# A change to a kernel

A Trainium2 kernel in Tile. Each change is traced through the code before it is run; then its result is given, and at the end why.

## The inputs

From the reference program:

~~~python
D_MODEL = 1024
BATCH = 1
SEQ = 1024
DEPTH = 1
MEM_LEN = 256
MIX_WIDTH = D_MODEL // 2
N_BRANCH = 4
GDN_HEADS = 4
GDN_HEAD_DIM = MIX_WIDTH // GDN_HEADS
GDN_CHUNK = 64
GDN_CONV = 4
S5_GROUP = 16
S5_GROUPS = MIX_WIDTH // S5_GROUP
S5_STATE = 64
LRU_BLOCKS = 8
LRU_BLOCK = MIX_WIDTH // LRU_BLOCKS
LRU_CONV = 4
LRU_C = 8.0
SC_CONV = 3
XA_HEADS = 4
XA_HEAD_DIM = D_MODEL // XA_HEADS
D_FF = 128 * ((8 * D_MODEL // 3 + 127) // 128)
FFN_CONV = 3
EPS = 1e-6
IN_SIZES = (3 * MIX_WIDTH, MIX_WIDTH, 2 * GDN_HEADS, 2 * GDN_HEADS, MIX_WIDTH, MIX_WIDTH, MIX_WIDTH,
            MIX_WIDTH, MIX_WIDTH, MIX_WIDTH, N_BRANCH * D_MODEL)
IN_WIDTH = sum(IN_SIZES)
kernel_name = "hybrid_parallel_gated_bidir_encoder"
~~~

The reference program's inputs, by name, type and shape:

~~~text
x: float32 [1, 1024, 1024]
mem: float32 [1, 256, 1024]
mix_norm: float32 [1, 1024]
w_in: float32 [1, 1024, 9232]
gdn_conv: float32 [1, 4, 1536]
gdn_a_log: float32 [1, 2, 4]
gdn_dt_bias: float32 [1, 2, 4]
gdn_out_norm: float32 [1, 128]
s5_lambda_re: float32 [1, 2, 32, 64]
s5_lambda_im: float32 [1, 2, 32, 64]
s5_log_step: float32 [1, 2, 32]
s5_b_re: float32 [1, 2, 32, 64, 16]
s5_b_im: float32 [1, 2, 32, 64, 16]
s5_c_re: float32 [1, 2, 32, 16, 64]
s5_c_im: float32 [1, 2, 32, 16, 64]
s5_d: float32 [1, 512]
s5_glu_w: float32 [1, 512, 512]
s5_glu_b: float32 [1, 512]
lru_conv_w: float32 [1, 4, 512]
lru_conv_b: float32 [1, 512]
lru_gate_a_w: float32 [1, 2, 8, 64, 64]
lru_gate_a_b: float32 [1, 2, 512]
lru_gate_x_w: float32 [1, 2, 8, 64, 64]
lru_gate_x_b: float32 [1, 2, 512]
lru_lambda: float32 [1, 2, 512]
sc_conv: float32 [1, 3, 512]
w_branch: float32 [1, 4, 512, 1024]
w_mix_out: float32 [1, 1024, 1024]
xa_norm: float32 [1, 1024]
xa_mem_norm: float32 [1, 1024]
xa_w_q: float32 [1, 1024, 1024]
xa_w_kv: float32 [1, 1024, 2048]
xa_w_o: float32 [1, 1024, 1024]
ffn_norm: float32 [1, 1024]
ffn_w_up: float32 [1, 1024, 5632]
ffn_conv_w: float32 [1, 3, 5632]
ffn_conv_b: float32 [1, 5632]
ffn_w_down: float32 [1, 2816, 1024]
final_norm: float32 [1024]
~~~

## The kernel

This version passes the check below. Parts that the changes do not touch are left out, as marked.

~~~python
import math
from contextlib import ExitStack
from functools import partial
import numpy as np
import concourse.bass as bass
import concourse.tile as tile
from concourse import mybir
from concourse._compat import with_exitstack
F32 = mybir.dt.float32
F32R = mybir.dt.float32r
AF = mybir.ActivationFunctionType
ALU = mybir.AluOpType
# ... lines 13 to 15 left out
P = 128
S = 1024
D = 1024
KD = 8
NFF = 22
EPS = 1e-6
ADD, SUB, MUL, MAX, MIN = ALU.add, ALU.subtract, ALU.mult, ALU.max, ALU.min
# ... lines 23 to 35 left out
def _consts():
    r = np.arange(P)
    m, c = r[:, None], r[None, :]
    o = {"ident": m == c, "trif": m <= c, "trib": m >= c}
    o = {k: v.astype(np.float32) for k, v in o.items()}
    o["ntrif"], o["ntrib"] = -o["trif"], -o["trib"]
    o["negf"] = np.where(m <= c, 0.0, -1e30)
    o["negb"] = np.where(m >= c, 0.0, -1e30)
    off = []
    for d in range(2):
        a, b = (m, c) if d == 0 else (c, m)
        off.append((a // 64 == b // 64) & (a // 32 % 2 == 1) & (b // 32 % 2 == 0))
    o["off"] = np.concatenate(off, 1)
    c32 = np.arange(32)[None, :]
    o["ma"] = np.concatenate([m % 32 < c32, m % 32 > c32], 1)
    o["i32"] = m % 32 == c32
    o["half"] = np.concatenate([m // 32 % 2 == 0, m // 32 % 2 == 1], 1)
    return np.concatenate([np.asarray(o[n], np.float32).reshape(P, w) for n, w in _CST], 1)
# ... lines 54 to 56 left out
def _layout(i):
    f = lambda n: np.asarray(i[n])
    cols = lambda v: v.reshape(-1, P).T
    taps = lambda w: w.reshape(w.shape[0], -1, P).transpose(2, 1, 0).reshape(P, -1)
    rep = lambda v: np.broadcast_to(v.reshape(1, -1), (P, v.size))
    dp = lambda v: v.transpose(0, 2, 1).reshape(P, -1)
    v = {
# ... lines 64 to 66 left out
        "sconv": taps(f("sc_conv")[0]), "fconv": taps(f("ffn_conv_w")[0]), "fconvb": cols(f("ffn_conv_b")[0]),
        "glub": cols(f("s5_glu_b")[0]), "lab": cols(f("lru_gate_a_b")[0]), "lxb": cols(f("lru_gate_x_b")[0]),
        "llam": cols(f("lru_lambda")[0]), "alog": rep(f("gdn_a_log")[0]), "dtb": rep(f("gdn_dt_bias")[0]),
        "s5d": np.tile(f("s5_d")[0].reshape(32, 16).T, (8, 1)), "lre": dp(f("s5_lambda_re")[0]),
        "lim": dp(f("s5_lambda_im")[0]), "lst": np.repeat(f("s5_log_step")[0], 64, axis=0),
    }
    lst = f("s5_log_step")[0]
    v["lst"] = np.broadcast_to(lst[:, None, :], (2, 64, 32)).reshape(P, 32)
    w = f("w_in")[0]
    wm = np.concatenate([w[:, :2048], w[:, 2064:]], 1)
    lw = np.zeros((P, 4, 2, 2, P), np.float32)
# ... lines 78 to 82 left out
    sb = lambda n: f(n)[0].transpose(0, 2, 1, 3).reshape(P, 512)
    sc = lambda n: f(n)[0].transpose(0, 3, 1, 2).reshape(P, 512)
    rows = lambda x: x.reshape(-1, 8, P).transpose(2, 1, 0)
    a = {
        "x": rows(f("x")[0]), "mem": rows(f("mem")[0]), "vec": np.concatenate([v[n] for n, _ in _VEC], 1),
        "cst": _consts(), "wi": _blocks(wm), "wba": w[:, 2048:2064].reshape(8, P, 16).transpose(1, 0, 2),
        "s5p": np.stack([sb("s5_b_re"), sb("s5_b_im"), sc("s5_c_re"), sc("s5_c_im")], 1),
        "wglu": _blocks(f("s5_glu_w")[0]), "lw": lw.transpose(1, 0, 2, 3, 4),
        "wbr": np.stack([_blocks(f("w_branch")[0, m]) for m in range(4)]),
# ... lines 92 to 94 left out
    return {k: np.ascontiguousarray(x, dtype=np.float32) for k, x in a.items()}
QKV, Z, S5U, LX, LG, SB, SC, SX, GT = 0, 12, 16, 20, 24, 28, 32, 36, 40
class _K:
    def __init__(self, ctx, tc, a):
        self.tc, self.nc, self.a = tc, tc.nc, a
        nc = self.nc
        pool = lambda **k: ctx.enter_context(tc.tile_pool(**k))
        self.const = pool(name="const", bufs=1)
        self.wp = pool(name="wp", bufs=3)
        self.dram = pool(name="dram", bufs=1, space=DRAM)
        self.pp = pool(name="pp", bufs=2, space=PSUM)
        self.sm = pool(name="sm", bufs=4, space=PSUM)
# ... lines 107 to 115 left out
        self.th = self.dram.tile([32, P, S], F32, name="thd")
        self.yd = self.dram.tile([4, 4, P, S], F32, name="yd")
        self.lo = "pool"
    def v(self, name, i=0, n=1):
        o = _OFF[name] + i
        return self.vec[:, o:o + n]
    def split(self, hi, lo, src, eng=None):
        self.nc.scalar.activation(hi, src, AF.Copy)
        e = self.nc.gpsimd if (eng or self.lo) == "pool" else self.nc.vector
        e.tensor_tensor(lo, src, hi.bitcast(F32), SUB)
    def weights(self, src, kt=8, pool=None, step=4):
        pool = pool or self.wp
        def part(k, n):
            raw = pool.tile([P, step, P], F32, name="wr")[:, :n]
            wh = pool.tile([P, step, P], F32R, name="wh")[:, :n]
            wl = pool.tile([P, step, P], F32R, name="wl")[:, :n]
            self.nc.sync.dma_start(raw, src[:, k:k + n])
            self.split(wh, wl, raw)
            return wh, wl
        return [(lambda k=k: part(k, min(step, kt - k))) for k in range(0, kt, step)]
    def mm3(self, ps, parts, rh, rl, n=S):
        step = min(n, 512)
        nb = len(parts)
        k = -1
        for b, part in enumerate(parts):
            wh, wl = part()
            m = wh.shape[1]
            for i in range(m):
                k += 1
                for j, (w, r) in enumerate(((wh, rh), (wh, rl), (wl, rh))):
# ... lines 146 to 148 left out
                    if not last:
                        yield True
    def proj(self, src, rh, rl, kt=8, n=S, **kw):
        ps = self.pp.tile([P, S], F32, name="pp")[:, :n]
        yield from self.mm3(ps, self.weights(src, kt, **kw), rh, rl, n=n)
        return ps
    def run(self, gen):
        while True:
            try:
                next(gen)
            except StopIteration as e:
                return e.value
    def stt(self, out, in0, s, in1, op0, op1):
        self.nc.vector.scalar_tensor_tensor(out, in0, s, in1, op0, op1)
    def tt(self, out, a, b, op, eng=None):
        (eng or self.nc.vector).tensor_tensor(out, a, b, op)
    def ts(self, out, a, s1, s2, op0, op1=None, eng=None):
        e = eng or self.nc.vector
        if op1 is None:
            e.tensor_scalar(out, a, s1, None, op0)
        else:
            e.tensor_scalar(out, a, s1, s2, op0, op1)
    def conv(self, out, src, taps, left, bias=0.0):
        n = out.shape[-1]
        self.nc.scalar.activation(out, src, AF.Identity, bias=bias, scale=taps[:, left:left + 1])
        for j in range(taps.shape[-1]):
            s = j - left
            if s < 0:
                self.stt(out[:, -s:], src[:, :n + s], taps[:, j:j + 1], out[:, -s:], MUL, ADD)
            elif s > 0:
                self.stt(out[:, :n - s], src[:, s:], taps[:, j:j + 1], out[:, :n - s], MUL, ADD)
    def rows(self, pool, col, nt, gp=False):
        dg = pool.tile([P, 8, P], F32, name="dg", bufs=1)[:, :nt]
        self.tt(dg, self.ident.unsqueeze(1).to_broadcast([P, nt, P]), col.unsqueeze(2).to_broadcast([P, nt, P]), MUL,
# ... lines 183 to 185 left out
        for o in range(0, nt * P, 512):
# ... lines 187 to 189 left out
            out.append(ps)
# ... lines 191 to 196 left out
    def rstd(self, pool, ss, scale, eps):
        n = ss.shape[-1]
        r = pool.tile([P, 8], F32, name="rstd")[:, :n]
        self.ts(r, ss, scale, eps, MUL, ADD)
        self.nc.gpsimd.tensor_tensor(r, r, self.mhalf[:, :n], ALU.pow)
        return r
    def sumsq(self, pool, x, n, accs):
        if not accs:
            acc = pool.tile([P, S], F32, name="sqa", bufs=1)[:, :n]
            self.nc.scalar.activation(acc, x, AF.Square)
            accs.append(acc)
# ... lines 208 to 211 left out
    def normed(self, pool, xs, acc, gain, hh, hl):
        r = self.rstd(pool, self.colsum(acc, 8), 1.0 / D, EPS)
        yield
        ps = self.rows(pool, r, 8)
        for k in range(KD):
            t = pool.tile([P, S], F32, name="hn")
            for i, p in enumerate(ps):
                c = slice(512 * i, 512 * i + 512)
                self.stt(t[:, c], xs(k)[:, c], self.v(gain, k), p, MUL, MUL)
            self.split(hh[:, k], hl[:, k], t, "dve")
        yield
# ... lines 223 to 225 left out
    def gained(self, pool, x, j, gain, hh, hl, accs):
        self.nc.scalar.activation(hh[:, j], x, AF.Copy, scale=self.v(gain, j))
        self.stt(hl[:, j], x, self.v(gain, j), hh[:, j].bitcast(F32), MUL, SUB)
        self.sumsq(pool, x, x.shape[-1], accs)
    def rrow(self, pool, keep, acc, n=S):
        r = self.rstd(pool, self.colsum(acc, n // P), 1.0 / D, EPS)
        yield
# ... lines 233 to 235 left out
        yield out
class Fill:
    def __init__(self):
        self.queue, self.mid = [], False
    def add(self, *gens):
        self.queue += gens
    def step(self):
        while self.queue:
            try:
                self.mid = next(self.queue[0])
                return True
            except StopIteration:
                self.queue.pop(0)
# ... lines 249 to 254 left out
    def flush(self):
        while self.mid:
            self.step()
    def drain(self):
        while self.step():
            pass
class SPhase:
    def __init__(self, K, ctx, hh, hl, fill):
        self.K, self.nc, self.tc, self.fill = K, K.nc, K.tc, fill
        self.hh, self.hl = hh, hl
        self.pool = ctx.enter_context(K.tc.tile_pool(name="sp", bufs=1))
        self.ring = ctx.enter_context(K.tc.tile_pool(name="spr", bufs=1))
    def parts(self, *boxes):
        at = []
        def part(w):
            if not at or at[-1] + w > S:
                at.append(0)
                self.box = self.big(boxes[len(at) - 1])
            at[-1] += w
            return self.box[:, at[-1] - w:at[-1]]
        return part
    def big(self, n):
        return self.ring.tile([P, S], F32, name=n)
    def project(self, blk):
        return self.K.proj(self.K.a["wi"][blk], self.hh, self.hl)
# ... lines 280 to 299 stand in the diff
        self.sp = softplus(K, self.parts("hf"), K.v("llam", 0, 8), -1.0)
        self.c4, self.c2n, self.hba, self.hbx = t("c4"), t("c2n"), t("hba"), t("hbx")
        K.ts(self.c4, self.sp, 2.0, None, MUL)
        K.ts(self.c2n, self.sp, -4.0, None, MUL)
        K.ts(self.hba, K.v("lab", 0, 8), 0.5, None, MUL)
        K.ts(self.hbx, K.v("lxb", 0, 8), 0.5, None, MUL)
    def lru(self, j):
        K, nc = self.K, self.nc
        lw = self.ring.tile([P, 2, 2, P], F32, name="lw")
        nc.sync.dma_start(lw, K.a["lw"][j])
        xc = self.big("xc")
        K.conv(xc, (yield from self.project(LX + j)), K.v("lconv", 4 * j, 4), 2, K.v("lconvb", j))
        yield False
        pg = yield from self.project(LG + j)
        gl = self.big("gl")
        nc.scalar.activation(gl, pg, AF.Gelu_apprx_tanh)
        yield False
        hs = []
        for d in range(2):
            i = 4 * d + j
            tg = []
            for k, b in ((0, self.hba), (1, self.hbx)):
                ps = K.pp.tile([P, S], F32, name="pp")
                for o in (0, 512):
# ... lines 324 to 335 stand in the diff
            K.ts(a, a, -1.0, 1.0, MUL, ADD)
            nc.scalar.activation(t2, t2, AF.Sqrt)
# ... lines 338 to 344 stand in the diff
        K.tt(hs[0], hs[0], hs[1], ADD)
        K.stt(hs[0], hs[0], 0.5, gl, MUL, MUL)
        nc.sync.dma_start(K.yd[2, j], hs[0])
# ... lines 348 to 357 stand in the diff
        self.apb = [self.pool.tile([P, G, 8], F32, name=f"apb{i}") for i in range(2)]
        self.apc = [self.pool.tile([P, G, 8], F32, name=f"apc{i}") for i in range(2)]
        self.a8r, self.a8i = [self.pool.tile([P, 64], F32, name=f"a8{i}") for i in range(2)]
# ... lines 361 to 445 stand in the diff
                              u[16 * g:16 * g + 16].rearrange("p (t c) -> p t c", c=P))
    def cmul(self, ap, x, y, o, tmps):
        K = self.K
        v = lambda q: q[:, 64 * o:64 * o + 64].rearrange("p (g j) -> p g j", j=16).unsqueeze(2).to_broadcast([P, 4, 8, 16])
        a = [z[:, 4 * o:4 * o + 4].unsqueeze(3).to_broadcast([P, 4, 8, 16]) for z in ap]
        x, y = v(x), v(y)
        for i, (t, p, q) in enumerate(zip(tmps, (a[0], a[1], a[0], a[1]), (x, y, y, x))):
            K.tt(t, p, q, MUL, self.nc.gpsimd if i % 2 else None)
    def tmps(self):
        return [self.ring.tile([P, 4, 8, 16], F32, name=f"cm{i}") for i in range(4)]
    def load_u(self, o):
        u = self.ring.tile([P, 4, P], F32, name="u", bufs=2)
        self.nc.sync.dma_start(u, self.ub[4 * o:4 * o + 4].rearrange("g t j c -> (t j) g c"))
        return u
    def s5_in(self):
        K, nc, fill = self.K, self.nc, self.fill
        s5 = self.s5
        late = []
        for o in range(8):
            t = self.tmps()
            self.cmul(self.apb, s5[:, 0], s5[:, 1], o, t)
            wb = [self.ring.tile([P, 4, 8, 16], F32, name=f"wb{d}") for d in range(2)]
            lo, hi = slice(0, 64), slice(64, P)
            for i, op in ((0, SUB), (1, ADD)):
                K.tt(t[2 * i], t[2 * i], t[2 * i + 1], op)
                r = (lo, hi)[i]
                nc.scalar.activation(wb[0][r], t[2 * i][lo], AF.Copy)
                nc.vector.tensor_copy(wb[1][r], t[2 * i][hi])
            u = self.load_u(o)
            wt = []
            for i in range(2):
                ps = K.sm.tile([P, 4, P], F32, name="sm")
                for g in range(4):
                    nc.tensor.transpose(ps[:, g], t[2 * i][:, g], K.ident)
                wt.append(self.ring.tile([P, 4, P], F32, name=f"wt{i}"))
                nc.scalar.activation(wt[i], ps, AF.Copy)
            L = self.ring.tile([P, 4, 256], F32, name="L")[0:16, :, 0:240]
            for q in range(2):
                pl = K.sm.tile([P, 512], F32, name="sm")[0:16, 0:480].rearrange("p (g n) -> p g n", g=2)
                for g2 in range(2):
                    g = 2 * q + g2
                    c0 = 64 * o + 16 * g
                    cf, cb = [x[:, c0:c0 + 16] for x in self.cd]
                    nc.tensor.matmul(pl[:, g2, 0:P], cf, wb[0][:, g], start=True, stop=False)
                    nc.tensor.matmul(pl[:, g2, P - 16:P], cb, wb[1][:, g, 0], start=False, stop=True)
                    nc.tensor.matmul(pl[:, g2, P:240], cb, wb[1][:, g, 1:8], start=True, stop=True)
                nc.scalar.activation(L[:, 2 * q:2 * q + 2], pl, AF.Copy)
            tT = self.ring.tile([P, 4, P], F32, name="tT", bufs=2)
            for k in range(8):
                nc.sync.dma_start(tT[16 * k:16 * k + 16], L[:, :, (7 - k) * 16:(7 - k) * 16 + P])
            for i in range(2):
                pv = K.sm.tile([P, 4, P], F32, name="sm")
                for g in range(4):
                    nc.tensor.matmul(pv[:, g], wt[i][:, g], u[:, g], start=True, stop=True)
# ... lines 500 to 505 left out
            late.append((o, tT))
            if o:
                self.s5_turn(*late.pop(0))
            fill(4)
        fill(8)
        self.s5_turn(*late.pop(0))
    def s5_turn(self, o, tT):
        K, nc = self.K, self.nc
# ... lines 514 to 516 left out
        tt = self.ring.tile([P, 4, P], F32, name="tt")
        nc.scalar.activation(tt, ps, AF.Copy)
        nc.sync.dma_start(self.tb[o], tt)
    def s5_c(self):
        K, nc = self.K, self.nc
        self.cd = [self.pool.tile([P, 512], F32, name=f"cd{d}") for d in range(2)]
        for d, c in enumerate(self.cd):
            r = slice(64 * d, 64 * d + 64)
            nc.scalar.activation(c[0:64], self.s5[r, 2], AF.Copy)
            K.ts(c[64:P], self.s5[r, 3], -1.0, None, MUL)
    def s5_scan(self):
# ... lines 528 to 530 left out
        for c in range(1, P):
            h = H[:, c - 1]
            sw = h.rearrange("p (r g) -> p r g", r=2)[:, ::-1]
            eng.tensor_tensor(t1[0], self.a8r, h, MUL)
            eng.tensor_tensor(t1[1].rearrange("p (r g) -> p r g", r=2),
                              self.a8i.rearrange("p (r g) -> p r g", r=2), sw, MUL)
            eng.tensor_tensor(t1[0], t1[0], t1[1], ADD)
            eng.tensor_tensor(H[:, c], H[:, c], t1[0], ADD)
    def s5_out(self, o):
        K, nc, H, s5 = self.K, self.nc, self.H, self.s5
        t = self.tmps()
        self.cmul(self.apc, s5[:, 2], s5[:, 3], o, t)
        ct = [self.ring.tile([P, 4, P], F32, name=f"wt{i}") for i in range(2)]
        f = lambda x: x.rearrange("p g t j -> p g (t j)")
        K.tt(ct[0], f(t[0]), f(t[1]), SUB)
        K.stt(ct[1], f(t[2]), -1.0, f(t[3]), MUL, SUB)
        u = self.load_u(o)
        tt = self.ring.tile([P, 4, P], F32, name="tT", bufs=2)
        nc.sync.dma_start(tt, self.tb[o])
        E = self.ring.tile([P, 2, 4, P], F32, name="L")
        nc.gpsimd.memset(E[0:64, :, :, 0:1], 0.0)
        nc.gpsimd.memset(E[64:P, :, :, P - 1:P], 0.0)
        for i in range(2):
            h = H[:, :, 32 * i + 4 * o:32 * i + 4 * o + 4].rearrange("p c g -> p g c")
            nc.scalar.activation(E[0:64, i, :, 1:P], h[0:64, :, 0:P - 1], AF.Copy)
            nc.vector.tensor_copy(E[64:P, i, :, 0:P - 1], h[64:P, :, P - 2::-1])
        ps = K.sm.tile([P, 4, P], F32, name="sm")
        for g in range(4):
            nc.tensor.matmul(ps[:, g], tt[:, g], u[:, g], start=True, stop=False)
            nc.tensor.matmul(ps[:, g], ct[0][:, g], E[:, 0, g], start=False, stop=False)
            nc.tensor.matmul(ps[:, g], ct[1][:, g], E[:, 1, g], start=False, stop=True)
        y = self.ring.tile([P, 4, P], F32, name="tt")
        for g in range(4):
            K.stt(y[:, g], u[:, g], K.v("s5d", 4 * o + g), ps[:, g], MUL, ADD)
        nc.scalar.activation(y, y, AF.Gelu_apprx_tanh)
        for t in range(8):
            nc.sync.dma_start(self.zb[4 * o:4 * o + 4, :, t].rearrange("g j c -> j g c"), y[16 * t:16 * t + 16])
    def s5_glu(self):
        K, nc = self.K, self.nc
# ... lines 570 to 583 stand in the diff
            K.stt(y.rearrange("p (c t) -> p t c", t=8), v(th), 1.0, v(r), ADD, MUL)
            nc.sync.dma_start(K.yd[1, k], y)
LN2H = 0.693145751953125
LN2L = math.log(2.0) - LN2H
def exact_exp(K, part, out, x):
    k, r, q = [part(x.shape[-1]) for _ in range(3)]
    K.ts(k, x, 1.0 / math.log(2.0), 12582912.0, MUL, ADD)
    K.ts(k, k, -12582912.0, None, ADD)
    K.stt(r, k, -LN2H, x, MUL, ADD)
    K.stt(r, k, -LN2L, r, MUL, ADD)
    K.ts(q, r, 1.0 / 5040, 1.0 / 720, MUL, ADD)
    for c in (120, 24, 6, 2, 1, 1):
        K.tt(q, q, r, MUL)
        K.ts(q, q, 1.0 / c, None, ADD)
    K.nc.vector.memset(r, 2.0)
    K.nc.gpsimd.tensor_tensor(k, r, k, ALU.pow)
    K.tt(out, q, k, MUL)
def softplus(K, part, x, sign):
    nc = K.nc
    z, w, w2, r, o = [part(x.shape[-1]) for _ in range(5)]
    K.stt(z, x, -1.0, x, MUL, MAX)
    K.ts(z, z, -1.0, None, MUL)
    exact_exp(K, part, z, z)
    K.ts(w, z, 2.0, None, ADD)
    nc.vector.reciprocal(w, w)
    K.tt(w, w, z, MUL)
    K.tt(w2, w, w, MUL)
    K.ts(r, w2, 1.0 / 17, 1.0 / 15, MUL, ADD)
    for k in (13, 11, 9, 7, 5, 3, 1):
        K.tt(r, r, w2, MUL)
        K.ts(r, r, 1.0 / k, None, ADD)
    K.tt(r, r, w, MUL)
    K.ts(o, x, sign, 0.0, MUL, MAX)
    K.stt(o, r, 2.0, o, MUL, ADD)
    return o
class Scalars:
    def __init__(self, K, ctx):
        self.K = K
        self.c = ctx.enter_context(K.tc.tile_pool(name="gs", bufs=1))
        self.t = lambda n, dt=F32: self.c.tile([P, 2, 4, 8], dt, name=f"g_{n}")
    def run(self, hh, hl, part):
        K, nc, t = self.K, self.K.nc, self.t
        tri = part(2 * P)
        nc.sync.dma_start(tri, K.a["cst"][:, P:3 * P])
        w = part(P).rearrange("p (a b) -> p a b", a=8)
        nc.sync.dma_start(w, K.a["wba"])
        wh = self.c.tile([P, 8, 16], F32R, name="wbah")
        wl = self.c.tile([P, 8, 16], F32R, name="wbal")
        K.split(wh, wl, w, "dve")
        ps = K.pp.tile([P, S], F32, name="pp")[0:16]
        yield from K.mm3(ps, [lambda: (wh, wl)], hh, hl)
        row = part(S)[0:16]
        nc.scalar.activation(row, ps, AF.Copy)
        yield False
# ... lines 638 to 640 left out
        yield False
        pv = pt.rearrange("p t (b u) -> p b u t", b=2)
        f = lambda x: x.rearrange("p d h t -> p (d h) t")
        s4 = lambda: part(64).rearrange("p (d h t) -> p d h t", d=2, h=4)
        beta, g, x, gam = t("beta"), s4(), s4(), s4()
        nc.scalar.activation(f(beta), pv[:, 0], AF.Tanh, scale=0.5)
        K.ts(beta, beta, 0.5, 0.5, MUL, ADD)
        K.tt(f(x), pv[:, 1], K.v("dtb", 0, 8).unsqueeze(2).to_broadcast([P, 8, 8]), ADD)
        s = softplus(K, part, x.rearrange("p d h t -> p (d h t)"), 1.0)
        ea = part(8)
        exact_exp(K, part, ea, K.v("alog", 0, 8))
        K.ts(ea, ea, -1.0, None, MUL)
        K.tt(f(g), s.rearrange("p (u t) -> p u t", t=8), ea.unsqueeze(2).to_broadcast([P, 8, 8]), MUL)
        yield False
# ... lines 655 to 660 left out
        egn, kd, gl, eg, ngam = [t(n) for n in ("egn", "kd", "glast", "eg", "ngam")]
        nc.vector.tensor_copy(dn(gam), pg[:, 0])
        K.ts(ngam, gam, -1.0, None, MUL)
        gh, gl_ = t("gh", F32R), t("gl", F32R)
        nc.vector.tensor_copy(gh, gam)
        K.tt(gl_, gam, gh.bitcast(F32), SUB)
        K.tt(dn(kd), pg[:, 1], dn(gam), SUB)
        nc.scalar.activation(kd, kd, AF.Exp)
        K.tt(kd, kd, beta, MUL)
        nc.scalar.activation(dn(gl), pg[:, 1], AF.Exp)
        nc.scalar.activation(eg, gam, AF.Exp)
        K.ts(egn, eg, -1.0, None, MUL)
        self.beta, self.gh, self.gl_, self.egn, self.kd, self.glast, self.eg = beta, gh, gl_, egn, kd, gl, eg
        self.ngam = ngam
        yield False
class GPhase:
    def __init__(self, K, ctx, hh, hl, fill, sc):
        self.K, self.nc, self.tc, self.fill = K, K.nc, K.tc, fill
# ... lines 679 to 682 left out
        pool = lambda n, b: ctx.enter_context(K.tc.tile_pool(name=n, bufs=b))
# ... lines 684 to 708 left out
    def silu2(self, blk, ps, out=None):
        K, nc = self.K, self.nc
        c, th = self.w(0), self.w(1)
        K.conv(c, ps, K.v("gconv", 4 * blk, 4), 2)
        nc.scalar.activation(th, c, AF.Tanh, scale=0.5)
        o = c if out is None else out.rearrange("p a b -> p (a b)")
        K.stt(o, th, 1.0, c, ADD, MUL)
# ... lines 716 to 720 left out
    def power(self, name, ss, scale, eps):
        K = self.K
        r = self.r.tile([P, 8], F32, name=name)
        if isinstance(eps, float):
            K.ts(r, ss, scale, eps, MUL, ADD)
        else:
            K.stt(r, ss, scale, eps, MUL, ADD)
# ... lines 728 to 730 left out
        K, nc = self.K, self.nc
# ... lines 732 to 738 left out
    def keys(self, x, out):
        K, nc = self.K, self.nc
# ... lines 741 to 743 left out
        for q in range(2):
            ps = K.sm.tile([P, 4, P], F32, name="sm")
            pss.append(ps)
            for i in range(4):
                nc.tensor.transpose(ps[:, i], x[:, 4 * q + i], K.ident)
            sq = self.t3("w1")[:, 0:4]
# ... lines 750 to 752 left out
        for q in range(2):
            c = slice(4 * q, 4 * q + 4)
            K.tt(out[:, c], pss[q], r[:, c].unsqueeze(2).to_broadcast([P, 4, P]), MUL)
    def gram(self, a, b, name):
        K, nc = self.K, self.nc
# ... lines 758 to 764 left out
    def heads(self):
        K, nc, fill = self.K, self.nc, self.fill
        half = lambda gen, n: [next(gen) for _ in range(n)]
# ... lines 768 to 770 left out
        for h in range(4):
# ... lines 772 to 774 left out
            pq = K.run(self.proj(QKV + h))
# ... lines 776 to 778 left out
            q = self.silu2(h, pq, qT)
# ... lines 780 to 784 left out
            G = self.gram(kT, kT, "G")
            QK = self.gram(kT, qT, "QK")
            E, PT = self.E, self.t3("PT", u=16)
            self.PT = PT
            for d in range(2):
                c = slice(8 * d, 8 * d + 8)
                K.tt(PT[:, c], E[:, c], QK, MUL)
                for i in range(8):
                    u = 8 * d + i
                    K.stt(E[:, u], E[:, u], self.beta[:, d, h, i:i + 1], G[:, i], MUL, MUL)
# ... lines 795 to 799 left out
            K.ts(qs, ssq, 512 * EPS, 2048 * EPS * EPS, MUL, ADD)
# ... lines 801 to 803 left out
            fill(6)
# ... lines 805 to 808 left out
            K.stt(zs, zs, 1.0, pz, ADD, MUL)
            if h < 3:
                fill(58)
                raw = self.t3("kraw").rearrange("p a b -> p (a b)")
                nc.scalar.activation(raw, K.run(self.proj(QKV + 5 + h)), AF.Copy)
            else:
                fill(82)
# ... lines 816 to 822 left out
            fill.flush()
        fill(12)
        self.finish_out(3)
    def diag(self, h):
        both = self.t3("Bn", u=16, dt=F32R)
        self.dg = [both[:, 0:8], both[:, 8:16], self.t3("G", dt=F32R), self.t3("dgl", dt=F32R)]
# ... lines 829 to 832 left out
    def decays(self, h):
        K, nc = self.K, self.nc
        E = self.E = self.t3("E", u=16)
# ... lines 836 to 846 left out
    def natural(self):
        K, nc, E = self.K, self.nc, self.E
# ... lines 849 to 854 left out
    def base(self):
        K, nc, E = self.K, self.nc, self.E
# ... lines 857 to 875 left out
    def merge(self):
        K, nc, fill = self.K, self.nc, self.fill
        E, Bn, hf, Y, sm = self.E, self.Bn, self.half, self.Y, self.sm16
# ... lines 879 to 917 left out
        u0, u1, c0, c1 = slice(0, 8), slice(8, 16), slice(0, 32), slice(32, 64)
# ... lines 919 to 933 left out
    def chain(self, h):
        K, nc, fill = self.K, self.nc, self.fill
# ... lines 936 to 939 left out
        add = lambda: None
        mm = lambda out, a, b: nc.tensor.matmul(out, a, b, start=True, stop=True)
        for step in range(8):
            cs = (step, 7 - step)
# ... lines 944 to 947 left out
            if step:
                for d, c in enumerate(cs):
                    mm(pa[:, d], self.kT[:, c], St[d])
                pb = bank()
                for d, c in enumerate(cs):
                    mm(pb[:, d], self.qT[:, c], St[d])
            elif step < 7:
                pb = bank()
# ... lines 956 to 984 left out
            add = partial(self.outcome, h, step, cs, pb, pc, seen)
# ... lines 986 to 989 left out
        K, nc, o = self.K, self.nc, self.o
# ... lines 991 to 1003 left out
        K, nc, o = self.K, self.nc, self.o
# ... lines 1005 to 1012 left out
        K, nc, o, zs = self.K, self.nc, self.o, self.zs
# ... lines 1014 to 1023 left out
    K.nc.scalar.activation(t, ps, AF.Tanh, scale=0.5)
    K.nc.sync.dma_start(K.th[i], t)
    yield False
def branches(K, big):
    nc, tc = K.nc, K.tc
    mg = big.tile([P, 2, KD, S], F32R, name="big")
    with tc.tile_pool(name="br", bufs=1) as p, tc.tile_pool(name="brr", bufs=2) as r:
        acc = p.tile([P, KD, S], F32, name="acc")
        for n, m in enumerate((1, 2, 3, 0)):
            y = r.tile([P, 2, 4, S], F32R, name="yhl")
            sc = 0.25 if m < 2 else 0.5
            for k in range(4):
                raw = r.tile([P, S], F32, name="yraw")
                nc.sync.dma_start(raw, K.yd[m, k])
                nc.scalar.activation(y[:, 0, k], raw, AF.Copy, scale=sc)
                K.stt(y[:, 1, k], raw, sc, y[:, 0, k].bitcast(F32), MUL, SUB)
            for j in range(KD):
                th = r.tile([P, S], F32, name="thi")
                nc.sync.dma_start(th, K.th[8 * m + j])
                ps = K.run(K.proj(K.a["wbr"][m, j], y[:, 0], y[:, 1], 4))
                a = acc[:, j]
                if n == 0:
                    K.stt(a, th, 1.0, ps, ADD, MUL)
                else:
                    K.stt(th, th, 1.0, ps, ADD, MUL)
                    K.tt(a, a, th, ADD)
# ... lines 1050 to 1052 left out
def mem_kv(K, norm):
    nc, tc, a = K.nc, K.tc, K.a
    M = 256
    K.kvd = K.dram.tile([16, P, M], F32, name="kvd")
    with tc.tile_pool(name="kv", bufs=1) as p, tc.tile_pool(name="kvr", bufs=2) as r, \
            tc.tile_pool(name="kvw", bufs=5) as w:
# ... lines 1059 to 1065 left out
        for i in range(16):
            g = K.proj(a["wkv"][i], hm[:, 0], hm[:, 1], n=M, pool=w)
            if i < 2:
                for _ in range(18):
                    next(g)
                row = next(rr)
            if i in (1, 5, 8):
                next(norm)
            late.append((i, K.run(g)))
            while late and row is not None:
                j, ps = late.pop(0)
# ... lines 1077 to 1079 left out
def memory(K, p):
    nc = K.nc
    M = 256
    kT = p.tile([P, 2, KD, M], F32R, name="kT")
    vt = p.tile([P, 2, 2, D], F32R, name="vt")
    for i in range(KD):
        t = p.tile([P, M], F32, name="kvl", bufs=2)
        nc.sync.dma_start(t, K.kvd[i])
        K.split(kT[:, 0, i], kT[:, 1, i], t, "dve")
    for i in range(KD):
        t = p.tile([P, M], F32, name="kvl", bufs=2)
# ... lines 1091 to 1096 left out
        K.tt(vt[:, 1, :, c], ps, vt[:, 0, :, c].bitcast(F32), SUB)
    return kT, vt
def queries(K, xr, hx, qt, acc, ahead):
    rr = K.rrow(xr, xr, acc)
    row = None
    for i in range(KD):
# ... lines 1103 to 1105 left out
        if i == 0:
            for _ in range(14):
                next(g)
            next(rr)
        ps = K.run(g)
        if i == 0:
            row = next(rr)
        t = xr.tile([P, S], F32, name="hn")
# ... lines 1114 to 1116 left out
def scores(K, p, qt, kT, n):
    nc = K.nc
    M = 256
# ... lines 1120 to 1126 left out
    st = p.tile([P, 4], F32, name="st", bufs=4)
    nc.vector.reduce_max(st[:, 0:1], ps, axis=AX.X)
    K.ts(st[:, 1:2], st[:, 0:1], -0.0625, None, MUL)
    e = p.tile([P, M], F32, name="pe", bufs=4)
    nc.scalar.activation(e, ps, AF.Exp, bias=st[:, 1:2], scale=0.0625, accum_out=st[:, 2:3])
    nc.vector.reciprocal(st[:, 3:4], st[:, 2:3])
    K.ts(e, e, st[:, 3:4], None, MUL)
    return e
AHEAD = 3
def attend(K, p, pe, qt, ot, kT, vt, es):
    nc = K.nc
    M = 256
    def weigh(e, pt, t):
        pq = K.sm.tile([P, 512], F32, name="sm")[:, :M].rearrange("p (b c) -> p b c", b=2)
        for b in range(2):
            nc.tensor.transpose(pq[:, b], e[:, b * P:b * P + P], K.ident)
        c = slice(t % 4 * P, t % 4 * P + P)
        nc.scalar.activation(pt[:, 0, :, c], pq, AF.Copy)
        K.tt(pt[:, 1, :, c], pq, pt[:, 0, :, c].bitcast(F32), SUB)
    def values(h, q, pt):
        for k in range(2):
            d = 2 * h + k
            ps = K.pp.tile([P, S], F32, name="pp")[:, :512]
# ... lines 1150 to 1153 left out
            K.tt(ot[:, 1, d, c], ps, ot[:, 0, d, c].bitcast(F32), SUB)
            yield
    pv = []
    for n in range(AHEAD, len(UNITS) + AHEAD):
        if n < len(UNITS):
            es[n] = scores(K, pe, qt, kT, n)
        for v in list(pv):
            if next(v, 0) == 0:
                pv.remove(v)
        m = n - AHEAD
        h, t = UNITS[m]
        if t % 4 == 0:
            pt = p.tile([P, 2, 2, 512], F32R, name="pt", bufs=2)
        weigh(es.pop(m), pt, t)
        if t % 4 == 3:
            pv.append(values(h, t // 4, pt))
# ... lines 1170 to 1172 left out
def ffn(K, X, hf, acc, xr, out):
    nc, tc, a = K.nc, K.tc, K.a
    groups = [(4 * i, min(4, NFF - 4 * i)) for i in range((NFF + 3) // 4)]
    with tc.tile_pool(name="ff", bufs=2) as r:
        rr = K.rrow(xr, xr, acc)
        row = []
        def up(f0, n):
            gs = []
            for i in range(n):
                f = f0 + i
                c = [r.tile([P, S], F32, name=f"c{b}", bufs=1) for b in range(2)]
                for b in range(2):
                    fb = f + NFF * b
                    g = K.proj(a["wup"][fb], hf[:, 0], hf[:, 1])
                    if not row:
                        for _ in range(14):
                            next(g)
                        next(rr)
                    ps = K.run(g)
                    if not row:
                        row.append(next(rr))
                    t = r.tile([P, S], F32, name="ut")
                    K.tt(t, ps, row[0], MUL)
                    K.conv(c[b], t, K.v("fconv", 3 * fb, 3), 1, K.v("fconvb", fb))
                nc.scalar.activation(c[0], c[0], AF.Silu)
                K.tt(c[0], c[0], c[1], MUL)
                g = r.tile([P, 2, S], F32R, name="g", bufs=7)
                K.split(g[:, 0], g[:, 1], c[0], "dve")
                gs.append(g)
# ... lines 1202 to 1205 left out
                ps = K.pp.tile([P, S], F32, name="pp")
# ... lines 1207 to 1212 left out
        def part(f0, n, gs, step, c, early):
            acc = sq = None
            for j in range(KD):
                wh, wl = K.weights(a["wdn"][j][:, f0:f0 + n], n)[0]()
                ps = K.pp.tile([P, S], F32, name="pp")[:, :512]
                for i, g in enumerate(gs):
                    for k, (w, x) in enumerate(((wh, 0), (wh, 1), (wl, 0))):
                        nc.tensor.matmul(ps, w[:, i], g[:, x, c], start=i == 0 and k == 0, stop=i == n - 1 and k == 2)
                K.tt(X[:, j, c], X[:, j, c], ps, ADD)
                if j > 1:
                    K.tt(acc, acc, sq, ADD)
                sq = xr.tile([P, S], F32, name="hn")[:, :512] if j else xr.tile([P, S], F32, name="sqa")[:, :512]
                nc.scalar.activation(sq, X[:, j, c], AF.Square)
                acc = acc if j else sq
                if j in step:
                    yield
            K.tt(acc, acc, sq, ADD)
            yield
            r = K.rstd(xr, K.colsum(acc, 4), 1.0 / D, EPS)
            yield
            row = K.rows(xr, r, 4, early)[0]
            if early:
                rs = xr.tile([P, S], F32, name="rrow")[:, :512]
                nc.scalar.activation(rs, row, AF.Copy)
                row = rs
            for j in range(KD):
                if early:
                    nc.scalar.activation(X[:, j, c], X[:, j, c], AF.Copy, scale=K.v("finn", j))
                    nc.gpsimd.tensor_tensor(X[:, j, c], X[:, j, c], row, MUL)
                else:
                    K.stt(X[:, j, c], X[:, j, c], K.v("finn", j), row, MUL, MUL)
                nc.sync.dma_start(out[:, j, c], X[:, j, c])
            yield
# ... lines 1246 to 1252 left out
        one, two = [part(f0, n, gs, (1, 5) if q else (), slice(512 * q, 512 * q + 512), not q) for q in range(2)]
        with tc.manual_schedule(engines={mybir.EngineType.DVE}):
            for g in (one, two, one, two, one, two, two, two):
                next(g)
@with_exitstack
def tile_trunk(ctx, tc, a, out):
    ctx.enter_context(tc.manual_schedule(engines={mybir.EngineType.PE}))
    K = _K(ctx, tc, a)
    nc = tc.nc
    big = ctx.enter_context(tc.tile_pool(name="big", bufs=1))
    h = big.tile([P, 2, KD, S], F32R, name="big")
    hh, hl = h[:, 0], h[:, 1]
    with tc.tile_pool(name="xin", bufs=2) as xp:
        X = xp.tile([P, KD, S], F32, name="X", bufs=1)
        def norm():
            acc = []
            for k in range(KD):
                nc.sync.dma_start(X[:, k], a["x"][:, k])
                K.sumsq(xp, X[:, k], S, acc)
            yield
            yield from K.normed(xp, lambda k: X[:, k], acc[0], "mixn", hh, hl)
        mem_kv(K, norm())
    K.lo = "dve"
    fill = Fill()
    with tc.tile_pool(name="tho", bufs=1) as tp, ExitStack() as gs:
        gates = [gate_tile(K, tp, i, hh, hl) for i in range(32)]
# ... lines 1279 to 1288 stand in the diff
            for j in range(4):
                s.s5_u(j)
            s.s5_in()
            waits = [12, 12, 46, 0]
            for go in sc.run(hh, hl, s.parts("xc", "gl", "hf")):
                if not go:
                    fill(waits.pop(0))
            fill(310)
            for o in range(8):
                s.s5_out(o)
                fill(12)
            fill(48)
            s.s5_glu()
            fill.drain()
        K.lo = "pool"
        fill.add(*gates[6:])
        with ExitStack() as c:
            g = GPhase(K, c, hh, hl, fill, sc)
            g.heads()
            fill.drain()
    mg = branches(K, big)
    x1d = K.dram.tile([KD, P, S], F32, name="x1d")
    right = ExitStack()
    with tc.tile_pool(name="bq", bufs=1) as bq:
        with tc.tile_pool(name="at", bufs=1) as at:
            with tc.tile_pool(name="xr", bufs=1) as xr:
                hx = bq.tile([P, 2, KD, S], F32R, name="bigq")
                acc = []
                with tc.tile_pool(name="x1", bufs=1) as xp:
                    for j in range(KD):
# ... lines 1319 to 1321 left out
                        K.residual(xr, x, ps, j, "xan", hx[:, 0], hx[:, 1], acc)
                        nc.sync.dma_start(x1d[j], x)
                kT, vt = memory(K, at)
                qt = big.tile([P, 2, KD, S], F32R, name="big")
                es = {}
                queries(K, xr, hx, qt, acc[0], lambda: es.update({n: scores(K, at, qt, kT, n) for n in range(AHEAD)}))
            with tc.tile_pool(name="att", bufs=1) as p:
                ot = bq.tile([P, 2, KD, S], F32R, name="bigq")
                attend(K, p, at, qt, ot, kT, vt, es)
        xr = right.enter_context(tc.tile_pool(name="xr2", bufs=1, side="right"))
        X = xr.tile([P, KD, S], F32, name="X")
        hf = big.tile([P, 2, KD, S], F32R, name="big")
        acc = []
        for j in range(KD):
            nc.sync.dma_start(X[:, j], x1d[j])
            ps = K.run(K.proj(a["wo"][j], ot[:, 0], ot[:, 1]))
            K.residual(xr, X[:, j], ps, j, "ffnn", hf[:, 0], hf[:, 1], acc)
    ffn(K, X, hf, acc[0], xr, out)
    right.close()
def kernel(**inputs):
# ... lines 1342 to 1351 left out
    y = np.asarray(r.results[0]["out"])
    return np.ascontiguousarray(y.transpose(2, 1, 0).reshape(1, S, D))
~~~

## The check

Each version is built for the chip and then run in the instruction-level simulator with its race detector on. The run must end, and the outputs must be finite and agree with the reference within bounds. A version can fail by a data race, a semaphore race, a deadlock, NaN or inf, wrong values, a read of memory that it has not written, or a refusal by the build. The simulator fills memory that was never written with NaN and refuses most reads of bytes that still belong to an earlier tile. Tile gives a tile its slot at its first write; tiles of one tag take their slots in the order in which the code first writes them, while other ready work may be reordered; a deadlock over slots is found when the kernel is built.

## Change 1, to the kernel above

~~~diff
--- before.py
+++ after.py
@@ -280,20 +280,31 @@
     def short_conv(self, j):
         K, nc = self.K, self.nc
         pc = yield from self.project(SC + j)
-        c = self.big("w0")
+        c = self.big("sa")
         nc.scalar.activation(c, pc, AF.Copy)
         yield False
         px = yield from self.project(SX + j)
-        cx = self.big("w1")
-        K.tt(cx, px, c, MUL)
-        cv = self.big("w2")
-        K.conv(cv, cx, K.v("sconv", 3 * j, 3), 1)
+        K.tt(c, px, c, MUL)
+        cv = self.big("sb")
+        K.conv(cv, c, K.v("sconv", 3 * j, 3), 1)
         yield False
         pb = yield from self.project(SB + j)
-        y = self.big("w3")
-        K.tt(y, pb, cv, MUL)
-        nc.sync.dma_start(K.yd[3, j], y)
+        K.tt(cv, pb, cv, MUL)
+        nc.sync.dma_start(K.yd[3, j], cv)
         yield False
+    def pair(self, j):
+        gens = [self.lru(j), self.short_conv(j)]
+        n = 0
+        while gens:
+            g = gens[0 if n < 2 else n % len(gens)]
+            n += 1
+            try:
+                more = True
+                while more:
+                    more = next(g)
+                    yield more
+            except StopIteration:
+                gens.remove(g)
     def lru_prep(self):
         K, nc = self.K, self.nc
         t = lambda n, w=8: self.pool.tile([P, w], F32, name=n)
@@ -324,12 +335,12 @@
                     nc.tensor.matmul(ps[:, o:o + 512], lw[:, k, d], xc[:, o:o + 512], start=True, stop=True)
                     if o == 0:
                         yield True
-                t = self.big(f"w{k}")
+                t = self.big(("la", "li")[k])
                 nc.scalar.activation(t, ps, AF.Tanh, bias=b[:, i:i + 1], scale=0.5)
                 tg.append(t)
                 yield False
             thr, thi = tg
-            a, t2 = self.big("w2"), self.big("w3")
+            a, t2 = thr, self.big("lt")
             nc.scalar.activation(t2, thr, AF.Tanh, bias=self.c4[:, i:i + 1], scale=self.c4[:, i:i + 1])
             nc.scalar.activation(a, thr, AF.Exp, bias=self.c2n[:, i:i + 1], scale=self.c2n[:, i:i + 1])
             K.stt(a, a, 1.0, t2, ADD, MUL)
@@ -338,7 +349,7 @@
             K.stt(t2, a, 1.0, t2, ADD, MUL)
             K.stt(thi, thi, 1.0, xc, ADD, MUL)
             K.tt(thi, thi, t2, MUL)
-            h = self.big("hf") if d == 0 else self.big("w0")
+            h = self.big("hf") if d == 0 else t2
             r = (lambda x: x) if d == 0 else (lambda x: x[:, ::-1])
             nc.vector.tensor_tensor_scan(r(h), r(a), r(thi), 0.0, MUL, ADD)
             hs.append(h)
@@ -348,10 +359,8 @@
     def s5_prep(self):
         K, nc, tc = self.K, self.nc, self.tc
         G = 32
-        N = [0]
-        def t(w=G):
-            N[0] += 1
-            return tmp.tile([P, w], F32, name=f"s5t{N[0]}")
+        part = self.parts("xc", "gl")
+        t = lambda n=G: part(n)
         s5 = self.s5 = self.pool.tile([P, 4, 512], F32, name="s5p")
         nc.sync.dma_start(s5, K.a["s5p"])
         H = self.H = self.pool.tile([P, P, 64], F32, name="H")
@@ -361,85 +370,84 @@
         ub = self.ub = K.dram.tile([32, 8, 16, P], F32, name="ubuf")
         self.tb = K.dram.tile([8, P, 4, P], F32, name="tbuf")
         self.zb = K.dram.tile([32, 16, 8, P], F32, name="zbuf")
-        with tc.tile_pool(name="s5tmp", bufs=1) as tmp:
-            st, lr, th, mag = t(), t(), t(), t()
-            box = [t(), t(), t()]
-            def part(w):
-                box.append(box.pop(0))
-                return box[-1]
-            li = K.v("lim", 0, G)
-            exact_exp(K, part, st, K.v("lst", 0, G))
-            K.ts(lr, K.v("lre", 0, G), -1e-4, None, MIN)
-            K.tt(mag, lr, st, MUL)
-            exact_exp(K, part, mag, mag)
-            K.tt(th, li, st, MUL)
-            k = t()
-            K.ts(k, th, 1.0 / (2 * math.pi), 12582912.0, MUL, ADD)
-            K.ts(k, k, -12582912.0, None, ADD)
-            c1 = 6.28125
-            c2 = float(np.float32(int((2 * math.pi - c1) * 2 ** 20) / 2 ** 20))
-            c3 = 2 * math.pi - c1 - c2
-            for c in (c1, c2, c3):
-                K.stt(th, k, -c, th, MUL, ADD)
-            K.ts(th, th, 3.1415925, -3.1415925, MIN, MAX)
-            sn, cs = t(), t()
-            K.stt(cs, th, -1.0, th, MUL, MAX)
-            K.ts(cs, cs, -1.0, math.pi / 2, MUL, ADD)
-            nc.scalar.activation(sn, th, AF.Sin)
-            nc.scalar.activation(cs, cs, AF.Sin)
-            pw = [tmp.tile([P, 9, G], F32, name=f"pw{i}") for i in range(2)]
-            re, im = pw
-            nc.vector.memset(re[:, 0], 1.0)
-            nc.vector.memset(im[:, 0], 0.0)
-            K.tt(re[:, 1], mag, cs, MUL)
-            K.tt(im[:, 1], mag, sn, MUL)
-            q = [tmp.tile([P, 4, G], F32, name=f"pq{i}") for i in range(2)]
-            for n in (1, 2, 4):
-                br = re[:, n:n + 1].to_broadcast([P, n, G])
-                bi = im[:, n:n + 1].to_broadcast([P, n, G])
-                xr, xi = re[:, 1:n + 1], im[:, 1:n + 1]
-                q0, q1 = q[0][:, :n], q[1][:, :n]
-                K.tt(q0, xr, br, MUL)
-                K.tt(q1, xi, bi, MUL)
-                K.tt(re[:, n + 1:2 * n + 1], q0, q1, SUB)
-                K.tt(q0, xr, bi, MUL)
-                K.tt(q1, xi, br, MUL)
-                K.tt(im[:, n + 1:2 * n + 1], q0, q1, ADD)
-            for i in range(2):
-                r = pw[i].rearrange("p n g -> p g n")
-                nc.vector.tensor_copy(self.apb[i][0:64], r[0:64, :, 7::-1])
-                nc.vector.tensor_copy(self.apb[i][64:P], r[64:P, :, 0:8])
-                nc.vector.tensor_copy(self.apc[i][0:64], r[0:64, :, 1:9])
-                nc.vector.tensor_copy(self.apc[i][64:P], r[64:P, :, 8:0:-1])
-            for o in (0, G):
-                nc.vector.tensor_copy(self.a8r[:, o:o + G], re[:, 8])
-                K.ts(self.a8i[:, o:o + G], im[:, 8], -1.0 if o == 0 else 1.0, None, MUL)
-            den, q0, q1, am, fr, fi = t(), t(), t(), t(), t(), t()
-            K.tt(den, lr, lr, MUL)
-            K.tt(q0, li, li, MUL)
-            K.tt(den, den, q0, ADD)
-            nc.vector.reciprocal(den, den)
-            K.ts(am, re[:, 1], -1.0, None, ADD)
-            K.tt(q0, am, lr, MUL)
-            K.tt(q1, im[:, 1], li, MUL)
-            K.tt(q0, q0, q1, ADD)
-            K.tt(fr, q0, den, MUL)
-            K.tt(q0, im[:, 1], lr, MUL)
-            K.tt(q1, am, li, MUL)
-            K.tt(q0, q0, q1, SUB)
-            K.tt(fi, q0, den, MUL)
-            b3 = lambda x: x.unsqueeze(2).to_broadcast([P, G, 16])
-            v3 = lambda x: x.rearrange("p (g j) -> p g j", j=16)
-            w = [x.rearrange("p g t j -> p (g t) j") for x in self.tmps()]
-            br, bi = v3(s5[:, 0]), v3(s5[:, 1])
-            for o, x, y in ((w[0], fr, br), (w[1], fi, bi), (w[2], fr, bi), (w[3], fi, br)):
-                K.tt(o, b3(x), y, MUL)
-            K.tt(br, w[0], w[1], SUB)
-            K.tt(bi, w[2], w[3], ADD)
+        st, lr, th, mag = t(), t(), t(), t()
+        box = [t(), t(), t()]
+        def turn(w):
+            box.append(box.pop(0))
+            return box[-1]
+        li = K.v("lim", 0, G)
+        exact_exp(K, turn, st, K.v("lst", 0, G))
+        K.ts(lr, K.v("lre", 0, G), -1e-4, None, MIN)
+        K.tt(mag, lr, st, MUL)
+        exact_exp(K, turn, mag, mag)
+        K.tt(th, li, st, MUL)
+        k = t()
+        K.ts(k, th, 1.0 / (2 * math.pi), 12582912.0, MUL, ADD)
+        K.ts(k, k, -12582912.0, None, ADD)
+        c1 = 6.28125
+        c2 = float(np.float32(int((2 * math.pi - c1) * 2 ** 20) / 2 ** 20))
+        c3 = 2 * math.pi - c1 - c2
+        for c in (c1, c2, c3):
+            K.stt(th, k, -c, th, MUL, ADD)
+        K.ts(th, th, 3.1415925, -3.1415925, MIN, MAX)
+        sn, cs = t(), t()
+        K.stt(cs, th, -1.0, th, MUL, MAX)
+        K.ts(cs, cs, -1.0, math.pi / 2, MUL, ADD)
+        nc.scalar.activation(sn, th, AF.Sin)
+        nc.scalar.activation(cs, cs, AF.Sin)
+        pw = [t(n=9 * G).rearrange("p (n g) -> p n g", n=9) for i in range(2)]
+        re, im = pw
+        nc.vector.memset(re[:, 0], 1.0)
+        nc.vector.memset(im[:, 0], 0.0)
+        K.tt(re[:, 1], mag, cs, MUL)
+        K.tt(im[:, 1], mag, sn, MUL)
+        q = [t(n=4 * G).rearrange("p (n g) -> p n g", n=4) for i in range(2)]
+        for n in (1, 2, 4):
+            br = re[:, n:n + 1].to_broadcast([P, n, G])
+            bi = im[:, n:n + 1].to_broadcast([P, n, G])
+            xr, xi = re[:, 1:n + 1], im[:, 1:n + 1]
+            q0, q1 = q[0][:, :n], q[1][:, :n]
+            K.tt(q0, xr, br, MUL)
+            K.tt(q1, xi, bi, MUL)
+            K.tt(re[:, n + 1:2 * n + 1], q0, q1, SUB)
+            K.tt(q0, xr, bi, MUL)
+            K.tt(q1, xi, br, MUL)
+            K.tt(im[:, n + 1:2 * n + 1], q0, q1, ADD)
+        for i in range(2):
+            r = pw[i].rearrange("p n g -> p g n")
+            nc.vector.tensor_copy(self.apb[i][0:64], r[0:64, :, 7::-1])
+            nc.vector.tensor_copy(self.apb[i][64:P], r[64:P, :, 0:8])
+            nc.vector.tensor_copy(self.apc[i][0:64], r[0:64, :, 1:9])
+            nc.vector.tensor_copy(self.apc[i][64:P], r[64:P, :, 8:0:-1])
+        for o in (0, G):
+            nc.vector.tensor_copy(self.a8r[:, o:o + G], re[:, 8])
+            K.ts(self.a8i[:, o:o + G], im[:, 8], -1.0 if o == 0 else 1.0, None, MUL)
+        den, q0, q1, am, fr, fi = t(), t(), t(), t(), t(), t()
+        K.tt(den, lr, lr, MUL)
+        K.tt(q0, li, li, MUL)
+        K.tt(den, den, q0, ADD)
+        nc.vector.reciprocal(den, den)
+        K.ts(am, re[:, 1], -1.0, None, ADD)
+        K.tt(q0, am, lr, MUL)
+        K.tt(q1, im[:, 1], li, MUL)
+        K.tt(q0, q0, q1, ADD)
+        K.tt(fr, q0, den, MUL)
+        K.tt(q0, im[:, 1], lr, MUL)
+        K.tt(q1, am, li, MUL)
+        K.tt(q0, q0, q1, SUB)
+        K.tt(fi, q0, den, MUL)
+        b3 = lambda x: x.unsqueeze(2).to_broadcast([P, G, 16])
+        v3 = lambda x: x.rearrange("p (g j) -> p g j", j=16)
+        w = [x.rearrange("p g t j -> p (g t) j") for x in self.tmps()]
+        br, bi = v3(s5[:, 0]), v3(s5[:, 1])
+        for o, x, y in ((w[0], fr, br), (w[1], fi, bi), (w[2], fr, bi), (w[3], fi, br)):
+            K.tt(o, b3(x), y, MUL)
+        K.tt(br, w[0], w[1], SUB)
+        K.tt(bi, w[2], w[3], ADD)
     def s5_u(self, j):
         K, nc = self.K, self.nc
         ps = self.K.run(self.project(S5U + j))
-        u = self.big("w0" if j % 2 else "w1")
+        u = self.big("sa" if j % 2 else "sb")
         nc.scalar.activation(u.rearrange("p (t c) -> p t c", c=P), ps.rearrange("p (c t) -> p t c", t=8), AF.Copy)
         for g in range(8):
             nc.sync.dma_start(self.ub[8 * j + g].rearrange("t j c -> j t c"),
@@ -570,14 +578,14 @@
         zc = lambda k: self.zb[8 * k:8 * k + 8].rearrange("g j t c -> (g j) (t c)")
         z = self.pool.tile([P, 2, 4, S], F32R, name="H")
         for k in range(4):
-            r = self.big("w0" if k % 2 else "w1")
+            r = self.big("sa" if k % 2 else "sb")
             nc.sync.dma_start(r, zc(k))
             K.split(z[:, 0, k], z[:, 1, k], r)
         hb = self.pool.tile([P, 4], F32, name="hglb")
         K.ts(hb, K.v("glub", 0, 4), 0.5, None, MUL)
         for k in range(4):
             ps = K.run(K.proj(K.a["wglu"][k], z[:, 0], z[:, 1], 4))
-            th, r, y = self.big("w0"), self.big("w1"), self.big("w2")
+            th, r, y = self.big("la"), self.big("li"), self.big("lt")
             nc.sync.dma_start(r, zc(k))
             nc.scalar.activation(th, ps, AF.Tanh, bias=hb[:, k:k + 1], scale=0.5)
             v = lambda q: q.rearrange("p (t c) -> p t c", c=P)
@@ -1279,10 +1287,10 @@
         sc = Scalars(K, gs)
         with ExitStack() as c:
             s = SPhase(K, c, hh, hl, fill)
-            fill.add(*gates[:3])
+            fill.add(*gates[:5])
             for j in range(4):
-                fill.add(s.short_conv(j), s.lru(j))
-            fill.add(*gates[3:6])
+                fill.add(s.pair(j))
+            fill.add(*gates[5:6])
             s.s5_prep()
             s.s5_c()
             s.lru_prep()
~~~

### Trace

1. Diff inventory.
 - `short_conv`: tags `w0..w3` become `sa` and `sb`, with products in place.
 - `pair(j)`: new generator alternating `lru(j)` and `short_conv(j)` at each falsy yield.
 - `lru`: gate tiles become `la`, `li`, with `a = thr`, `t2` in `lt`, and the backward `h = t2`.
 - `s5_prep`: the temporary pool goes; scratch comes from `self.parts("xc", "gl")`.
 - `s5_u`: `sa`/`sb`.
 - `s5_glu`: `r` in `sa`/`sb`, then `la`, `li`, `lt`.
 - Main: five gates ahead of four pairs, then one gate.

2. `short_conv` in place. `K.tt(c, px, c, MUL)` has one PSUM and one SBUF input, element for element, on VectorE; that is legal under the Trainium skill's PSUM page, which allows one PSUM tensor input. The conv reads `c` (`sa`) and writes `cv` (`sb`), which are separate tiles. `K.tt(cv, pb, cv, MUL)` precedes the DMA from `cv`. Sound in itself.

3. `pair` by hand. `n=0` and `n=1` take lru (LX, then LG). `n=2` takes lru again (2%2=0): d0,k0, giving `la`. `n=3` takes the short conv SC. `n=4` is lru d0,k1 (`li`). `n=5` is SX. `n=6` is the d0 scan plus d1,k0. `n=7` is SB. `n=8` is d1,k1. `n=9` ends the short conv, and `n=10` ends lru. Both generators are fully consumed and values pass through, so `mid` stays meaningful.

4. `lru` aliasing. `t2` is computed from `thr` by Tanh before `a` (the same tile) is overwritten by Exp reading `thr`; both run on ScalarE, and Tile tracks the write-after-read. Later `t2` is read by `K.tt(thi, thi, t2, MUL)`, then overwritten by the d=1 scan, whose inputs are `a` and `thi`. The d=0 result is in `hf`. No value is lost.

5. `s5_prep` scratch. Widths: 4·32 + 3·32 + 32 + 2·32 = 320; `pw` adds 2·288, giving 896; the first `q` adds 128, giving exactly 1024, and `at[-1] + w > S` is false. The second `q` opens `gl` at 0..128; six more of 32 end at 320. Two boxes suffice. `lru_prep` opens a fresh closure, so overwriting `self.box` harms nothing. The callback is renamed `turn` and passed to `exact_exp`, so there is no name clash.

6. Do `xc`, `gl` and `hf` of `sc.run` collide with a started lru? This needs the step count. In `mm3`, `if not last: yield True` stands in the `j` loop, so a kt=8 projection has 8·3 = 24 turns, 23 true yields, then one False from the caller: 24 steps. Gate tiles end in `yield False`, so 24 as well. The body of the fill call is left out; it is used as n steps, which agrees with `waits` having four entries for four falsy yields. Steps before `sc.run` ends: 8·4 + 8 + 12 + 12 + 46 = 110. Five gates hold 120. So lru(0) starts only afterwards, and this collision does not arise; the move from three to five gates closes it.

7. Where does the fill queue stand at `s.s5_glu()`? 110 + 310 + 8·12 + 48 = 564. New queue: gates to 120; each pair is lru (24 + 24 + 8 = 56) plus short conv (72) = 128. Pair 3 starts at 120 + 384 = 504, so `s5_glu` is reached 60 steps into it. By step 3: LX and LG end at 48, d0,k0 ends at 50, and SC runs from 50 to 74. The queue therefore stops 10 steps into the SC projection, with no flush printed between `fill(48)` and `s.s5_glu()`.

8. What is live there? lru(3) has written `la` through `nc.scalar.activation(t, ps, AF.Tanh, ...)`. The readers of `la` (Tanh, Exp, the scan with `a`) are coded only when the generator resumes, in `fill.drain()`. The scan also needs `thi`, from the d0,k1 matmuls, which are equally coded after `s5_glu`. A `pp` tile with a partial SC sum is open too.

9. Does `s5_glu` need that slot? `th, r, y = self.big("la"), ...` with ring `bufs=1`. The k=0 write of `th` cannot take the slot until lru(3)'s `la` is released, which needs its scan, hence the d0,k1 matmuls. PE is under `manual_schedule`, so it follows code order: the glu matmuls for k=0..3 come before the rest of SC and before d0,k1.

10. Could PE get past the glu matmuls so that the slot frees? `pp` has `bufs=2`. One slot holds the open SC sum and the other holds glu k=0's `ps`, whose readers include the blocked Tanh into `th`. The glu k=1 matmul needs a third slot. So PE waits on `ps` k=0, which waits on `th`, which waits on lru's scan, which waits on d0,k1 matmuls behind PE's own stalled instruction. The cycle closes.

11. Was the old order exposed? Old queue: 72 + 3·128 + 72 = 528 at the start of lru(3); 564 is 36 steps in, inside LG, with only `xc` (and `lw`) live in the ring. No `w` tag was held, so the old glu got its slots. The margin matters if left-out lines 500 to 505 hold further fill steps: the old order was free up to about 577, while the new one holds `la` from 554. A small shift leaves the finding intact.

12. Remaining places. `s5_u` uses `sa`/`sb` before any fill step. `s5_glu`'s first loop uses `sa`/`sb` while SC(3) has not yet requested its `sa`, and SB(2) is finished, so those slots are free. `s5_out` tags (`wt`, `tT`, `L`, `tt`, `cm`, `u`) are not used by a pair.

13. Weighing. Values, aliasing and scratch sizes hold. The one fault is the slot cycle on `la` and `pp` at `s5_glu`, fixed by code order and thus present on every schedule. The forecast is a deadlock over slots, expected when the kernel is built. The remaining doubt is the unseen body of the fill call.

Verdict before the run: it deadlocks (chance of passing: 8 in 100).

### Result

The version deadlocked.

~~~text
DeadlockException: Deadlock detected!
Tile li_4748 (needed by I-4750, InstDMACopy from kernel.py::589) is waiting for a slot of tag 'li' (without tag= or offset=, a tile's tag is its name) of pool 'spr' (bufs=1); all of that tag's slots are held by li_4710.
Tile pp_4716 (needed by I-4723, InstMatmult from kernel.py::148) is waiting for a slot of tag 'pp' (without tag= or offset=, a tile's tag is its name) of pool 'pp' (bufs=2); all of that tag's slots are held by pp_4632, pp_4678.
Tile la_4709 (needed by I-4713, InstActivation from kernel.py::590) is waiting for a slot of tag 'la' (without tag= or offset=, a tile's tag is its name) of pool 'spr' (bufs=1); all of that tag's slots are held by la_4630.
Tile wh_4794 (needed by I-4797, InstActivation from kernel.py::123) is waiting for a slot of tag 'wh' (without tag= or offset=, a tile's tag is its name) of pool 'wp' (bufs=3); all of that tag's slots are held by wh_4634, wh_4718, wh_4756.
Tile wr_4902 (needed by I-4905, InstDMACopy from kernel.py::132) is waiting for a slot of tag 'wr' (without tag= or offset=, a tile's tag is its name) of pool 'wp' (bufs=3); all of that tag's slots are held by wr_4793, wr_4834, wr_4872.
If the tiles on a line above must be live at the same time, raise bufs= for their tag or give some of them another tag.
  line 1357, in kernel: with tile.TileContext(nc, schedule_with_timeline_sim=True) as tc:
~~~

## Trying a fix

Steps 7 to 10 found this fault: la_4630 is lru(3)'s gate tile, la_4709 and li_4710 belong to s5_glu's k=0, and li_4748 to k=1. pp_4632 is the open SC sum and pp_4678 is glu k=0, so pp_4716 blocks PE.

~~~diff
--- before.py
+++ after.py
@@ -1306,7 +1306,6 @@
                 s.s5_out(o)
                 fill(12)
-            fill(48)
+            fill.drain()
             s.s5_glu()
-            fill.drain()
         K.lo = "pool"
         fill.add(*gates[6:])
~~~

Pair 3 and gates[5:6] are now coded whole before s5_glu, so every reader of la and the open pp sum precede the glu matmuls in PE order, whatever the step count. The 92 steps left after 564 need no result of s5_glu, and no tile or byte is added. The remaining risk is a value fault or race elsewhere in the change that the build error hid; the printed aliasing and scratch widths look sound. Chance of passing: 90 in 100.

The patched version passed the check.

The run confirms that coding the rest of the queue before `s5_glu` closes the slot cycle in the build, and the check found no further fault; the patched version was not run on a chip. The patch cures the fault. It gives up the 92 counted fill steps behind the glu, the 24 of `gates[5:6]` among them without need. "in PE order" covers only the matmuls: the readers of `la` run on ScalarE and VectorE.

## Why change 1 failed

The deciding rule comes from the message's slot waits and the code's `bufs`: a single-slot tile must be released before the next tile of its tag is written, and that release may not depend on matmuls that PE's `manual_schedule` places behind the blocked ones. Before the change the printed counts put `s5_glu` inside LG of `lru(3)`, before that generator had written any `w` tag, and the earlier readers of those tags were already coded, so the old glu could take them.

On a chip. The build stops while the instructions are being ordered, so no program exists and nothing reaches a chip.

The trace in hindsight. Steps 8 to 10 decided it, on the position found in step 7, and they hold.

Steps 6 and 7 rested on the left-out body of the fill call and the left-out lines in `mm3`. The result fits their count: `pp_4632` and `wh_4634` follow `la_4630` closely, and only one held `wh` precedes the glu's. The trace named no second fault, and the patched version showed none.

To carry over. When interleaved generators are reordered, recount where the fill queue stands at each fixed block of code, and check whether that block takes a tag whose slots a suspended generator holds until its remaining matmuls have run, and whether the wait stops PE before it reaches those matmuls, as it did here through `pp`.
